# A change to a kernel

A Trainium2 kernel in raw Bass. Each change is traced through the code before it is run; then its result is given, and at the end why.

## The inputs

From the reference program:

~~~python
D_MODEL = 1024
BATCH = 1
SEQ = 1024
DEPTH = 1
PLE_DIM = 256
GRID_W = 64
H_DIFF = 4
DH_DIFF = 64
DV_DIFF = 2 * DH_DIFF
H_NA = 8
DH_NA = 64
WIN_R = 8
WIN_C = 16
N_BUCKETS = 32
MAX_DIST = 128
Q_BLOCK = 128
W_A = H_DIFF * DV_DIFF
W_B = H_NA * DH_NA
D_MIX = W_A + W_B
SPLITS = (
    2 * H_DIFF * DH_DIFF,
    2 * H_DIFF * DH_DIFF,
    W_A,
    W_A,
    W_B,
    W_B,
    W_B,
    W_B,
)
D_IN = sum(SPLITS)
EPS = 1e-6
NEG = -1e30
_first_inputs = first_inputs
_narrow_inputs = first_inputs
DEPTH_2 = 2
SSM_GROUP = 16
N_GROUPS = D_MODEL // SSM_GROUP
SSM_STATE = 64
DT_MIN = 1e-3
DT_MAX = 1e-1
N_HEADS = 8
QK_NOPE = 128
QK_ROPE = 64
V_HEAD = 128
Q_LORA = 384
KV_LORA = 256
ROPE_THETA = 10000.0
SM_SCALE = (QK_NOPE + QK_ROPE) ** -0.5
NEG_INF = -1e30
D_FF = 4 * D_MODEL
N_A_LAYERS = DEPTH_2 // 2
N_B_LAYERS = DEPTH_2 - N_A_LAYERS
DN_ALPHA = (2 * DEPTH_2) ** 0.25
DN_BETA = (8 * DEPTH_2) ** -0.25
LN_EPS = 1e-5
RMS_EPS = 1e-6
_drawn_inputs = setup_inputs
def setup_inputs(seed=0):
    out = dict(first_inputs(seed))
    for name, value in second_inputs(seed + 1).items():
        if name != "x":
            out[name + "_2"] = value
    return out
def setup_inputs(seed=0):
    import zlib
    import numpy as np
    out = dict(_drawn_inputs(seed))
    spreads = {}
    factors = {'ssm_lam_re_2': 8.0,
     'ssm_lam_im_2': 2.829,
     'ssm_log_dt_2': 2.872,
     'ssm_b_re_2': 3.937,
     'ssm_b_im_2': 3.941,
     'ssm_c_re_2': 4.003,
     'ssm_c_im_2': 3.935,
     'kv_norm_g_2': 8.0,
     'q_norm_g_2': 8.0}
    for name, (base, spread) in spreads.items():
        noise = np.random.default_rng([zlib.crc32(name.encode()), seed]).standard_normal(out[name].shape)
        drawn = base * np.exp(spread * noise) if base else spread * noise
        out[name] = __import__('jax').numpy.asarray(drawn.astype(out[name].dtype))
    for name, factor in factors.items():
        out[name] = (out[name] * factor).astype(out[name].dtype)
    return out
~~~

## The kernel

This version passes the check below. Parts that the changes do not touch are left out, as marked.

~~~python
from contextlib import ExitStack
import numpy as np
import concourse.bass as bass
from concourse import mybir
F32 = mybir.dt.float32
F32R = mybir.dt.float32r
I32 = mybir.dt.int32
ALU = mybir.AluOpType
ACT = mybir.ActivationFunctionType
AX_X = mybir.AxisListType.X
P = 128
SEQ = 1024
D = 1024
NT = SEQ // P
KT = D // P
# ... lines 16 to 241 left out
class Mixers:
    LOWS = (-14, 72, 88)
    def __init__(self, nc, chip, io):
# ... lines 245 to 253 left out
        self.s = at("scores", 104, [P, 2, 2, SEQ])
# ... lines 255 to 281 left out
        self.xgain = at("xgain", 136, [P, D])
        self.xjunk = at("xjunk", 140, [P, D])
        self.hot = at("onehot", 152, [32, 2048])
        self.bvec = at("bvec", 160, [H_DIFF, 2048])
        self.table = at("t5table", 168, [32, H_DIFF])
        self.lamv = at("lamv", 169, [1, 4, DH])
        self.prod = at("lamprod", 170, [1, 2, DH])
        self.lsum = at("lamsum", 171, [1, 2])
        self.lexp = at("lamexp", 171.25, [1, 2])
        self.lrow = at("lamrow", 171.5, [1, 1])
        self.onerow = at("onerow", 172, [1, P])
        self.wide = at("rpbwide", 198.5, [H_NA * 15, 127])
UNITS = [(kind, n) for n in range(4) for kind in "DN"]
REACH = {0: (0, 4, 6), 1: (0, 4, 4), 6: (4, 4, 2), 7: (4, 4, 0)}
def grid_keys(t):
    return REACH.get(t, (t - 2, 5, None))
def column_block(u):
    kind, n = UNITS[u]
    return n if kind == "D" else H_DIFF + n
def stage_mixers(nc, chip, io, ws, x1, x_rows):
    m = Mixers(nc, chip, io)
    NU, STEPS = len(UNITS), NT * len(UNITS)
    x_tok = io["x"].rearrange("(j p) d -> p j d", p=P)
    w_in = io["w_in"].rearrange("(k p) n -> p k n", p=P)
    ROUNDS = [((0,), j) for j in range(NT)] + [((1,), j) for j in range(4)] + [((1, 2), j) for j in range(4, NT)]
    for u in range(NU - 1):
        for t in range(NT):
# ... lines 309 to 315 stand in the diff
        u, i = a // NT, a % NT
        return u, (i if u == 0 else (i + 4) % NT)
    def head_taken(a):
        u, j = head_tile(a)
        r, = (r for r, (cs, tile) in enumerate(ROUNDS) if 2 * u in cs and tile == j)
        return TAKEN[r] + 1 + sorted(ROUNDS[r][0]).index(2 * u)
    def head_rows(u, j):
        return m.qkn_odd[:, j - 4, :] if j >= 4 and u % 2 else m.qkn[:, j, :]
    def chunk_rows(c, k):
        return m.w[c % 3].at(slice(None), k, slice(None))
    def pair_rows(cs, k):
        a, b = sorted(c % 3 for c in cs)
        hi = m.win_hi[:, 16 * a + k:16 * b + k + 1:16 * (b - a), :]
        first, last = (Mixers.LOWS[n] - Mixers.LOWS[0] + k for n in (a, b))
        return Pair(hi, m.win_lo[:, first:last + 1:last - first, :])
    def banked(cs, c):
        part = sorted(x % 3 for x in cs).index(c % 3)
        return chip.ps[:, 6, part * CH:(part + 1) * CH]
    def kind_of(g):
        return UNITS[g // NT][0] if g < STEPS else None
    def dense_before(g):
        return sum(kind_of(e) == "D" for e in range(g))
    def grids_before(g):
        return g - dense_before(g)
    def heads_made(u, q):
        return sum(UNITS[e][0] == "N" for e in range(u)) * 2 + q + 1
    def gate_bank(u):
        return 6 if u == NU - 1 else 4
    def out_rows(u, q):
        rows = chip.ps[:, 4, :] if UNITS[u][0] == "D" else m.yu[:, 4 * q:4 * q + 4, :].rearrange("p n i -> p (n i)")
# ... lines 346 to 348 left out
    with ExitStack() as ctx:
# ... lines 350 to 355 left out
        (s_whi, s_split, s_p, s_pe, s_sq, s_red, s_rp, s_qn, s_qt, s_qh, s_ql) = sems(
            nc, ctx, "mxp", "whi split p pe sq red rp qn qt qh ql")
        (s_strip, s_edge, s_mask, s_maskd, s_colm, s_sc, s_add, s_nm, s_exp, s_dn, s_r, s_a, s_t, s_ta, s_td, s_o,
# ... lines 359 to 372 left out
        def columns(c):
            kind, n = UNITS[c // 2]
# ... lines 375 to 377 left out
        def _(sp):
            def weights(c):
                if c >= 2 * NU:
# ... lines 381 to 432 left out
            for u in range(NU - 1):
# ... lines 434 to 439 left out
                if u < NU - 2:
                    sp.wait_ge(s_add, 2 * (NT * u + NT))
                    (strips if UNITS[u][0] == "D" else edges)(UNITS[u][1] + 1)
            sp.wait_ge(s_p, len(ROUNDS))
            sp.wait_ge(s_split, 8 * NU)
            ws.load(sp, 0, first=True)
            for u in range(NU - 2):
                back(u)
            store(NU - 2)
            back(NU - 2)
            sp.dma_start(x1[:, :, :], x_rows).then_inc(s_x1, 16)
            sp.wait_ge(s_back, 32 * (NU - 1))
            sp.wait_ge(s_x1, 16)
        @block.gpsimd
        def _(pool):
# ... lines 455 to 481 left out
            def gate(u, q):
# ... lines 483 to 485 left out
                if UNITS[u][0] == "D":
# ... lines 487 to 547 left out
            for u in range(NU):
                for t in range(NT):
# ... lines 550 to 552 left out
                    if a < NT * NU:
# ... lines 554 to 556 left out
                    if 4 * (2 * u + 4) + t < 8 * NU:
                        split(4 * (2 * u + 4) + t)
                    if UNITS[u][0] == "D" and t in (4, 5):
                        grid_bias(UNITS[u][1], t - 4)
                    if u == NU - 1 and t == 2:
                        pool.wait_ge(s_out, NT * (NU - 1))
                        ws.do_split(pool, 0, 0)
        @block.tensor
        def _(pe):
            def norm_transposes(j):
                pe.wait_ge(s_xn, j + 1)
                if j >= 2:
                    pe.wait_ge(s_xl, 2 * (j - 1))
                for k in range(KT):
                    last = nc.tensor.transpose(chip.ps[:, 2 * (j % 2) + k // 4, (k % 4) * P:(k % 4 + 1) * P],
                                               m.x[:, j, k * P:k * P + P], chip.ident[:, :])
                    if k % 4 == 3:
                        last.then_inc(s_xt, 1)
            def distance_bias(n):
                nc.tensor.matmul(chip.ps[0:H_DIFF, 4 + n, :], m.table[:, :], m.hot[:, n * HALF:(n + 1) * HALF],
                                 start=True, stop=True).then_inc(s_cm, 1)
            def project(r, ks=range(KT)):
                cs, j = ROUNDS[r]
                if r == 0 or cs != ROUNDS[r - 1][0]:
                    pe.wait_ge(s_split, 4 * (max(cs) + 1))
                if cs == (0,):
                    pe.wait_ge(s_xl, 2 * (j + 1))
                pe.wait_ge(s_pe, TAKEN[r])
                if len(cs) == 2:
                    out, rows = chip.ps[:, 6, :].rearrange("p (a n) -> p a n", a=2), pair_rows
                else:
                    out, rows = chip.ps[:, 6, 0:CH], lambda cs, k: chunk_rows(cs[0], k)
                for k in ks:
                    last = mm3(nc, out, m.xt.at(slice(None), k, slice(j * P, j * P + P)), rows(cs, k), k == 0, k == KT - 1)
                if ks[-1] == KT - 1:
# ... lines 592 to 597 stand in the diff
                                                   head_rows(u, 4 * (a % 2) + j)[:, (a // 2) * P:(a // 2 + 1) * P],
                                                   chip.ident[:, :])
                    last.then_inc(s_qt, 1)
            passes = ((m.qk.hi, m.qk.hi), (m.qk.hi, m.qk.lo), (m.qk.lo, m.qk.hi))
            def scores(g):
                u, t = g // NT, g % NT
                if t == 0:
                    pe.wait_ge(s_ql, 4 * (u + 1))
                pe.wait_ge(s_add, 2 * g)
                if kind_of(g) == "D":
                    parts = [(h * HALF, HALF, h) for h in range(2)]
                    first = 0
                else:
                    first, n, _ = grid_keys(t)
                    parts = [(0, HALF, 0), (HALF, P, 1)][:1 + (n == 5)]
                for c0, w, h in parts:
                    for n, (q, k) in enumerate(passes):
                        for c in range(2):
                            rows = slice(DH * c, DH * c + DH)
                            last = nc.tensor.matmul(chip.ps[:, 2 * c + h, 0:w], q[rows, 0, t * P:(t + 1) * P],
                                                    k[rows, 1, first * P + c0:first * P + c0 + w], start=n == 0, stop=n == 2)
                            if n == 2 and h == parts[-1][2]:
                                last.then_inc(s_sc, 1)
            def out_taken(u, q):
                if UNITS[u][0] == "D":
                    pe.wait_ge(s_yl, 2 * u + q + 1)
                else:
                    pe.wait_ge(s_yg, heads_made(u, q))
            def transposes(g):
                u, t = g // NT, g % NT
                pe.wait_ge(s_ta, g)
                pe.wait_ge(s_td, g)
                if t == 2 and u:
                    out_taken(u - 1, 1)
                if t == 5 and u < NU - 1:
                    out_taken(u, 0)
                if t >= 6 and u < NU - 1:
# ... lines 635 to 640 left out
                    pe.wait_ge(s_nr, 2 * grids_before(g) + 2)
                    blocks = [(4 + n // 4, n % 4, p[:, n // 4, (n % 4) * P:(n % 4 + 1) * P]) for n in range(8)]
                    if grid_keys(t)[1] == 5:
                        pe.wait_ge(s_out, g)
                        for e in range(2):
                            nc.tensor.transpose(chip.ps[:, 7, e * P:(e + 1) * P], p[:, e, HALF:HALF + P], chip.ident[:, :])
                for bank, n, src in blocks:
                    last = nc.tensor.transpose(chip.ps[:, bank, n * P:(n + 1) * P], src, chip.ident[:, :])
                    if n == 3:
                        last.then_inc(s_t, 1)
            def values(g):
                u, t = g // NT, g % NT
                pe.wait_ge(s_ta, g + 1)
                pe.wait_ge(s_td, g + 1)
                pe.wait_ge(s_out, g)
                if t == 0:
                    pe.wait_ge(s_pe, TAKEN[PROLOGUE + NT * u])
                if kind_of(g) == "D":
                    for n in range(8):
                        last = nc.tensor.matmul(chip.ps[:, 7, 0:P], m.at[:, g % 2, n * P:(n + 1) * P],
                                                m.vz[:, u % 2, n, 0:P], start=n == 0, stop=n == 7)
                else:
                    first, n, _ = grid_keys(t)
                    for b in range(n):
                        for e in range(2):
                            rows = slice(e * DH, (e + 1) * DH)
                            last = nc.tensor.matmul(chip.ps[rows, 7, 0:P], m.vz[:, u % 2, first + b, rows],
# ... lines 668 to 679 stand in the diff
                    src = m.yu[:, 4 * q + n, :] if UNITS[u][0] == "D" else m.vz[:, u % 2, 4 * q + n, P:2 * P]
                    last = nc.tensor.transpose(chip.ps[:, gate_bank(u), n * P:(n + 1) * P], src, chip.ident[:, :])
                last.then_inc(s_yt, 1)
            def keep_going(t, count):
                if t == 0:
                    pe.wait_ge(s_pe, 2 * NT * NU)
                if t == 5:
                    pe.wait_ge(s_yg, heads_made(NU - 1, 0))
                stay_awake(nc, chip, 6, count)
            def begin_output(j):
                if j == 0:
                    pe.wait_ge(s_add, 2 * NT * NU)
                    pe.wait_ge(s_back, 32 * (NU - 1))
                    pe.wait_ge(ws.split, 1)
                for i, k in enumerate(column_block(u) for u in range(NU - 1)):
                    mm3(nc, chip.ps[:, j, 0:CH], m.yt.at(slice(None), k, slice(j * P, j * P + P)),
                        ws.bufs[0].at(slice(None), k, slice(None)), i == 0, False)
            pe.wait_ge(s_ident, 1)
            stay_awake(nc, chip, 7, 24)
            norm_transposes(0)
            pe.wait_ge(s_load, 32)
            for n in range(4):
                distance_bias(n)
            pe.wait_ge(s_bv, 4)
            project(0)
            norm_transposes(1)
            norm_transposes(2)
            project(1)
            norm_transposes(3)
            for j in range(2, NT):
                project(j)
                if j + 2 < NT:
                    norm_transposes(j + 2)
                if j == 7:
                    pe.wait_ge(s_const, 2)
                    pe.wait_ge(s_v, 4)
                    nc.tensor.matmul(chip.ps[:, 7, 0:1], m.onerow[:, :], m.lrow[:, :], start=True, stop=True).then_inc(s_cm, 1)
            for n in range(NT, 2 * NT):
                project(n)
                if n == NT + 2:
                    head_transposes(0, (0, 1))
                if n == NT + 4:
                    pe.wait_ge(s_ql, 2)
                    head_transposes(0, (2, 3))
                if n >= NT + 6:
                    scores(n - NT - 6)
            for u in range(NU):
                for t in range(NT):
                    g = NT * u + t
                    more = u < NU - 1
                    if not more and t < 7:
                        keep_going(t, 3)
# ... lines 732 to 765 stand in the diff
            begin_output(3)
        @block.scalar
        def _(act):
            def row_squares(j):
                act.wait_ge(s_xin[j], 16)
                if j:
                    act.wait_ge(s_xs, j)
                nc.scalar.activation(m.xjunk[:, :], m.x[:, j, :], ACT.Square, scale=D ** -0.5,
                                     accum_out=m.ssx[:, j:j + 1]).then_inc(s_xs, 1)
            def norm_hi(j):
                for h in range(2):
                    act.wait_ge(s_xt, 2 * j + h + 1)
                    nc.scalar.activation(m.xt.hi[:, 4 * h:4 * h + 4, j * P:(j + 1) * P],
                                         chip.ps[:, 2 * (j % 2) + h, :].rearrange("p (k c) -> p k c", k=4),
                                         ACT.Copy).then_inc(s_xh, 1)
            def taken(r):
                cs, j = ROUNDS[r]
                act.wait_ge(s_p, r + 1)
                for c in sorted(cs):
                    src = banked(cs, c) if len(cs) == 2 else chip.ps[:, 6, 0:CH]
                    (values_taken if c % 2 else heads_taken)(c // 2, j, src)
            def values_taken(u, j, src):
                if u == 0 and j == 0:
                    act.wait_ge(s_bst, 16)
                if u >= 2 and j % 4 == 0:
                    if j == 0:
                        act.wait_ge(s_o, NT * (u - 1))
                    if UNITS[u][0] == "D":
# ... lines 794 to 796 left out
                nc.scalar.activation(m.vz[:, u % 2, j, :], src, ACT.Copy).then_inc(s_pe, 1)
            def heads_taken(u, j, src):
# ... lines 799 to 807 left out
                nc.scalar.activation(head_rows(u, j), src, ACT.Copy).then_inc(s_pe, 1)
            def head_hi(u, a):
                gain = m.gains[:, 2 * (UNITS[u][0] == "N") + a // 2:2 * (UNITS[u][0] == "N") + a // 2 + 1]
                act.wait_ge(s_qt, 4 * u + a + 1)
                nc.scalar.activation(m.qk.hi[:, a // 2, (a % 2) * HALF:(a % 2 + 1) * HALF], chip.ps[:, 4 + a % 2, :],
                                     ACT.Copy, scale=gain).then_inc(s_qh, 1)
            def expo(g, c):
                w = SEQ if kind_of(g) == "D" else grid_keys(g % NT)[1] * P
                act.wait_ge(s_nm, 2 * g + c + 1)
                nc.scalar.activation(m.s[:, g % 2, c, 0:w], m.s[:, g % 2, c, 0:w], ACT.Exp, bias=m.mx[:, g % 2, c:c + 1],
                                     accum_out=m.z[:, g % 2, c:c + 1]).then_inc(s_exp, 1)
            def down(g):
                if kind_of(g) == "D":
                    act.wait_ge(s_exp, 2 * g + 1)
                    nc.scalar.activation(m.s[:, g % 2, 0, :], m.s[:, g % 2, 0, :], ACT.Copy, scale=DOWN).then_inc(s_dn, 1)
            def evacuate(g):
                dense, five = kind_of(g) == "D", grid_keys(g % NT)[1] == 5
# ... lines 825 to 827 left out
                last = nc.scalar.activation(m.at[:, g % 2 if dense else 0, 0:HALF], chip.ps[:, 4, :], ACT.Copy)
                if not dense and five:
                    last = nc.scalar.activation(m.at[:, :, HALF:HALF + P],
                                                chip.ps[:, 7, 0:2 * P].rearrange("p (e n) -> p e n", e=2), ACT.Copy)
                last.then_inc(s_ta, 1)
            def squares(g):
                if kind_of(g) == "D":
                    act.wait_ge(s_o, g + 1)
                    nc.scalar.activation(m.at[:, g % 2, 0:P], chip.ps[:, 7, 0:P], ACT.Square, scale=m.r[:, g % 2, 0:1],
                                         accum_out=m.ss[:, g % 2, :]).then_inc(s_ss, 1)
            def out_hi(u, q):
                if UNITS[u][0] == "D":
                    act.wait_ge(s_yt, 2 * u + q + 1)
                else:
                    act.wait_ge(s_yg, heads_made(u, q))
                if u < NU - 1:
                    if q == 0 and u:
                        act.wait_ge(s_yd, 32 * u)
                    dst = m.yst.hi[:, :]
                else:
                    dst = m.yt.hi[:, column_block(u), :]
                nc.scalar.activation(token_cols(dst, q), out_rows(u, q), ACT.Copy).then_inc(s_yh, 1)
# ... lines 850 to 857 left out
            taken(0)
# ... lines 859 to 861 left out
            taken(1)
            norm_hi(3)
            act.wait_ge(s_v, 2)
            nc.scalar.activation(m.lexp[:, :], m.lsum[:, :], ACT.Exp).then_inc(s_e, 1)
            for j in range(2, NT):
                taken(j)
                if j + 2 < NT:
                    norm_hi(j + 2)
                if j + 4 < NT:
                    row_squares(j + 4)
            act.wait_ge(s_gs, 3)
            for n in range(NT, 2 * NT):
                taken(n)
                if n in (NT + 2, NT + 4):
                    head_hi(0, n - NT - 2)
                    head_hi(0, n - NT - 1)
                if n == NT + 6:
                    expo(0, 0)
                    down(0)
            expo(0, 1)
            expo(1, 0)
            down(1)
            expo(1, 1)
            for u in range(NU):
                for t in range(NT):
                    g = NT * u + t
                    more = u < NU - 1
                    evacuate(g)
# ... lines 890 to 923 stand in the diff
            def normalise(j):
                dve.wait_ge(s_xp, j + 1)
                nc.vector.scalar_tensor_tensor(m.x[:, j, :], m.x[:, j, :], m.rx[:, j:j + 1], m.xgain[:, :],
                                               ALU.mult, ALU.mult).then_inc(s_xn, 1)
            def norm_lo(j):
                for h in range(2):
                    dve.wait_ge(s_xh, 2 * j + h + 1)
                    hi, lo = (t[:, 4 * h:4 * h + 4, j * P:(j + 1) * P] for t in (m.xt.hi, m.xt.lo))
                    nc.vector.tensor_tensor(lo, chip.ps[:, 2 * (j % 2) + h, :].rearrange("p (k c) -> p k c", k=4), f32(hi),
                                            ALU.subtract).then_inc(s_xl, 1)
            def distance_bias(n):
                dve.wait_ge(s_cm, n + 1)
                nc.vector.tensor_copy(m.bvec[:, n * HALF:(n + 1) * HALF], chip.ps[0:H_DIFF, 4 + n, :]).then_inc(s_bv, 1)
            def head_sums(a):
                dve.wait_ge(s_sq, a + 1)
                if a >= 2:
                    dve.wait_ge(s_rp, a - 1)
                nc.vector.reduce_sum(m.ss4[:, a % 2, :], m.sq[:, a % 2, :, :], axis=AX_X).then_inc(s_red, 1)
            def head_scale(a):
                dve.wait_ge(s_rp, a + 1)
                dve.wait_ge(s_pe, head_taken(a))
                t = head_rows(*head_tile(a)).rearrange("p (h d) -> p h d", d=DH)
                nc.vector.tensor_tensor(t, t, m.rq[:, a % 2, :].unsqueeze(2).to_broadcast([P, 4, DH]), ALU.mult).then_inc(s_qn, 1)
            def head_lo(u, a):
                gain = m.gains[:, 2 * (UNITS[u][0] == "N") + a // 2:2 * (UNITS[u][0] == "N") + a // 2 + 1]
                dve.wait_ge(s_qh, 4 * u + a + 1)
                hi, lo = (t[:, a // 2, (a % 2) * HALF:(a % 2 + 1) * HALF] for t in (m.qk.hi, m.qk.lo))
                nc.vector.scalar_tensor_tensor(lo, chip.ps[:, 4 + a % 2, :], gain, f32(hi), ALU.mult,
                                               ALU.subtract).then_inc(s_ql, 1)
            def biased(g, heads=(0, 1)):
                u, t = g // NT, g % NT
                dense, n = kind_of(g) == "D", UNITS[u][1]
                first, blocks, row = grid_keys(t)
                w = SEQ if dense else blocks * P
                if t == 0:
                    if dense:
                        dve.wait_ge(s_strip, 16 * (n + 1))
                    else:
                        dve.wait_ge(s_maskd, 6 * n + 6)
                for c in heads:
                    if dense:
                        bias = m.strip[:, (7 - t) * P:(7 - t) * P + SEQ]
                    elif row is None:
                        bias = m.inner[:, c, :]
                    else:
                        bias = m.edge[:, c, row * GRID_W:row * GRID_W + w]
                    dve.wait_ge(s_sc, 2 * g + c + 1)
                    nc.vector.tensor_tensor_reduce(
                        m.s[:, g % 2, c, 0:w], chip.ps[:, 2 * c:2 * c + 2, :].rearrange("p a n -> p (a n)")[:, 0:w],
                        bias, 1.0, NEG if dense else 2 * NEG, ALU.add, ALU.max, m.mx[:, g % 2, c:c + 1]).then_inc(s_add, 1)
                    dve.wait_ge(s_add, 2 * g + c + 1)
                    nc.vector.tensor_scalar(m.mx[:, g % 2, c:c + 1], m.mx[:, g % 2, c:c + 1], -1.0, None,
                                            ALU.mult).then_inc(s_nm, 1)
# ... lines 977 to 999 left out
            def evacuate(g):
                dve.wait_ge(s_t, 2 * g + 2)
                dst = m.at[:, g % 2, HALF:SEQ] if kind_of(g) == "D" else m.at[:, 1, 0:HALF]
                nc.vector.tensor_copy(dst, chip.ps[:, 5, :]).then_inc(s_td, 1)
            def variance(g):
                d = dense_before(g)
                dve.wait_ge(s_ss, d + 1)
                nc.vector.tensor_scalar(m.rs[:, g % 2, 0:1], m.ss[:, g % 2, :], 1.0 / P, EPS * DOWN * DOWN,
                                        ALU.mult, ALU.add).then_inc(s_var, 1)
                nc.vector.tensor_scalar(m.rs[:, g % 2, 1:2], m.ss[:, g % 2, :], SUM_LIMIT, None, ALU.is_le).then_inc(s_var, 1)
            def finish(g):
                u, t = g // NT, g % NT
                if t % 4 == 0 and u:
                    if UNITS[u - 1][0] == "D":
# ... lines 1014 to 1025 left out
            def gated(u, q):
                if UNITS[u][0] == "N":
# ... lines 1028 to 1031 left out
            def out_lo(u, q):
                dve.wait_ge(s_yh, 2 * u + q + 1)
                pair = (m.yst.hi[:, :], m.yst.lo[:, :]) if u < NU - 1 else (
                    m.yt.hi[:, column_block(u), :], m.yt.lo[:, column_block(u), :])
                hi, lo = (token_cols(t, q) for t in pair)
                nc.vector.tensor_tensor(lo, out_rows(u, q), f32(hi), ALU.subtract).then_inc(s_yl, 1)
# ... lines 1038 to 1048 left out
            head_scale(0)
# ... lines 1050 to 1057 left out
            head_scale(1)
            for j in range(2, NT):
# ... lines 1060 to 1064 left out
                head_scale(j)
# ... lines 1066 to 1068 left out
                    dve.wait_ge(s_v, 3)
                    nc.vector.tensor_scalar(m.lrow[:, :], m.lrow[:, :], -LAM_INIT, DOWN, ALU.add, ALU.mult).then_inc(s_v, 1)
            dve.wait_ge(s_cm, 5)
            nc.vector.tensor_copy(chip.lamneg[:, :], chip.ps[:, 7, 0:1]).then_inc(s_v, 1)
            dve.wait_ge(s_v, 5)
            for a in range(4):
                head_lo(0, a)
            head_sums(NT)
            head_sums(NT + 1)
            head_scale(NT)
            head_sums(NT + 2)
            head_scale(NT + 1)
            biased(0)
            head_scale(NT + 2)
            combine(0)
            biased(1)
            for u in range(NU):
                dense = UNITS[u][0] == "D"
                for t in range(NT):
                    g, a = NT * u + t, NT * (u + 1) + t + 3
                    more = u < NU - 1
                    if not dense and g and (more or t in (0, 7)):
                        finish(g - 1)
                    if a < NT * NU:
                        head_sums(a)
                    if more and t == 7:
                        biased(g + 1)
# ... lines 1096 to 1134 stand in the diff
    return m.yt
def product_stream(nc, chip, tag, w, raw, order, first, second, third):
    w_v = w.rearrange("(k p) n -> p k n", p=P)
    size = 4 * KT * CH // KB
    ws = Stream(nc, chip, None, tag + "w", (raw, first, second, third), KT, CH,
                lambda raw, n: [(raw[:, :, :], w_v[:, :, order[n] * CH:(order[n] + 1) * CH])])
    both, bufs = [], []
    for part in range(2):
        a, c = (at[part] if isinstance(at, tuple) else at + size * part for at in (first, third))
        low, last = min(a, c), abs(a - c) // size
        span = chip.at(f"{tag}w_span{part}", low, [P, last + 1, KT, CH], F32R)
        both.append(span[:, 0:last + 1:last, :, :].rearrange("p a k n -> p k a n"))
        bufs.append([span[:, (at - low) // size, :, :] for at in (a, c)])
    ws.bufs[0], ws.bufs[2] = (Pair(bufs[0][n], bufs[1][n]) for n in range(2))
    ws.both = Pair(*both)
    return ws
class Ready:
    def __init__(self, loads, splits, first_half, second_half):
        self.loads, self.splits, self.halves = loads, splits, (first_half, second_half)
def wait_all(eng, waits):
    for sem, value in waits:
        eng.wait_ge(sem, value)
class Product:
    CHUNKS = D // CH
    WIDE = 2
    def __init__(self, nc, chip, tag, ws, rows, x, x_scale, norm, ready):
        self.nc, self.chip, self.ws, self.rows, self.x, self.x_scale, self.norm = nc, chip, ws, rows, x, x_scale, norm
# ... lines 1162 to 1186 left out
    def pe(self, pe):
        ps, norm = self.chip.ps, self.norm
        for n in range(2):
            pe.wait_ge(self.ws.split, n + 1)
            for j in range(NT):
                if n:
                    pe.wait_ge(self.added, j + 1)
                elif j % 4 == 0:
# ... lines 1195 to 1327 left out
def stage_mixer_product(nc, chip, io, ws, yt, x, xt, pt, t, then):
# ... lines 1329 to 1332 left out
    with ExitStack() as ctx:
# ... lines 1334 to 1377 left out
        def _(pe):
# ... lines 1379 to 1403 left out
            for u in range(narrow):
# ... lines 1405 to 1409 left out
                blocks = (column_block(len(UNITS) - 1),) if u < 4 else range(KT)
# ... lines 1411 to 1481 left out
        def _(dve):
# ... lines 1483 to 1505 left out
            def turn():
                if tiles[0] > narrow + lows[0] + 1 or (tiles[0] == narrow + NT and lows[0] < NT):
                    low_parts()
                elif embedded[0] < 4 and tiles[0] == (12, 13, 15, 16)[embedded[0]]:
                    embedding_low()
                elif tiles[0] < narrow + NT:
# ... lines 1512 to 2115 left out
class TermWeights:
    TERMS = 7
    STEPS = 11
# ... lines 2119 to 2168 left out
def stage_mlp(nc, block, chip, tag, product, w1, w2, xt, x, at1, at2, norm, store=None, latent=None, heads=None):
# ... lines 2170 to 2174 left out
    with ExitStack() as ctx:
# ... lines 2176 to 2292 left out
        def _(pe):
# ... lines 2294 to 2380 left out
            for j in range(4):
                pe.wait_ge(norm.lo, 2 * j + 2)
                latent.project(pe, j)
# ... lines 2384 to 2388 left out
            latent.project(pe, 4)
            norm.turn(pe, 6)
            latent.project(pe, 5)
# ... lines 2392 to 2395 left out
            latent.project(pe, 6)
            latent.turn(pe, 2)
            latent.turn(pe, 3)
            latent.project(pe, 7)
# ... lines 2400 to 2411 left out
        def _(act):
# ... lines 2413 to 2469 left out
            latent.squares(act, 0, 0)
            norm.scale(act, 2)
            latent.scale(act, 0, 0)
            latent.squares(act, 0, 1)
# ... lines 2474 to 2477 left out
            for j in range(1, NT):
                latent.squares(act, j, 0)
# ... lines 2480 to 2482 left out
                latent.squares(act, j, 1)
# ... lines 2484 to 2634 left out
class Latents:
# ... lines 2636 to 2717 left out
    def project(self, pe, j):
        for m in range(2):
            width = (KV_LORA + ROPE, Q_LORA)[m]
            if j:
                pe.wait_ge(self.scaled[m], j)
                if m == 0:
                    pe.wait_ge(self.rt_done, 4 * j)
            else:
                pe.wait_ge(self.split, (m + 1) * (KT // 2))
            for k in range(KT):
                last = mm3(self.nc, self.chip.ps[:, 2 + m, 0:width], self.rows.at(slice(None), k, slice(j * P, j * P + P)),
                           self.w[m].at(slice(None), k, slice(None)), k == 0, k == KT - 1)
            last.then_inc(self.made[m], 1)
    def squares(self, act, j, m):
        w = self.WIDTH[m]
        act.wait_ge(self.made[m], j + 1)
        self.nc.scalar.activation(self.c[m][:, j, :], self.chip.ps[:, 2 + m, 0:w], ACT.Square,
                                  accum_out=self.var[:, j, m:m + 1]).then_inc(self.squared[m], 1)
# ... lines 2736 to 2881 left out
def stage_attention(nc, block, chip, io, latent, heads, ot, product):
    KQ, KV = Q_LORA // P, KV_LORA // P
    cqt, kropet, wp = latent.cqt, latent.kropet, heads.w
    with ExitStack() as ctx:
        (s_k, s_kh, s_kl, s_rope, s_parts, s_nope, s_qh, s_ql, s_fd, s_rh, s_rl, s_v, s_vd, s_sc, s_mx, s_nm, s_ex,
         s_inv, s_t, s_ta, s_td, s_o, s_rows, s_ot, s_oh, s_ol, s_mask, s_round) = sems(
# ... lines 2888 to 2904 left out
        values = ValueWeights(nc, chip, io, 124)
# ... lines 2906 to 2916 left out
        def _(sp):
            sp.wait_ge(latent.turned, NT)
            values.load(sp, 0)
            for h in range(1, N_HEADS):
                sp.wait_ge(s_nope, 2 * h)
                heads.load(sp, h)
                if h % 2:
                    sp.wait_ge(s_v, 2 * (h + 1))
                    if h + 1 < N_HEADS:
                        values.load(sp, (h + 1) // 2)
# ... lines 2927 to 2931 left out
        def _(pool):
# ... lines 2933 to 2937 left out
            values.do_split(pool, 0)
            for h in range(1, N_HEADS):
                heads.do_split(pool, h)
                if h % 2 and h + 1 < N_HEADS:
                    values.do_split(pool, (h + 1) // 2)
            product.ws.do_split(pool, 0, 0)
        @block.tensor
        def _(pe):
            pe.sem_inc(s_ol, NT)
            def project(bank, w, rows_of, parts_of, half):
                for k in range(parts_of):
                    last = mm3(nc, chip.ps[:, bank, :], w(k), rows_of.at(slice(None), k, cols(half)), k == 0, k == parts_of - 1)
                return last
            def keys(h, half):
                pe.wait_ge(heads.split, 2 * h + 1)
                last = project(half, lambda k: wp[0].at(slice(None), k, slice(None)), ckvt, KV, half)
                last.then_inc(s_k, 1)
            def rope(h, half):
                pe.wait_ge(heads.split, 2 * h + 2)
                last = project(4 + half, lambda k: wp[1].at(slice(None), k, slice(NOPE, NOPE + P)), cqt, KQ, half)
                last.then_inc(s_rope, 1)
            def nope(h, half):
                last = project(2 + half, lambda k: wp[1].at(slice(None), k, slice(0, NOPE)), cqt, KQ, half)
# ... lines 2961 to 2964 left out
            def value_tiles(p, half):
                pe.wait_ge(values.split, p + 1)
                for t in range(4 * half, 4 * half + 4):
                    for k in range(KV):
                        last = mm3(nc, chip.ps[:, VALUE_BANK[t // 2], (t % 2) * 2 * P:(t % 2 + 1) * 2 * P],
                                   ckvt.at(slice(None), k, slice(t * P, t * P + P)), values.at(k), k == 0, k == KV - 1)
                    if t % 2:
                        last.then_inc(s_v, 1)
            def scores(h, t):
                w = (t + 1) * P
                for c0 in range(0, w, HALF):
                    n = min(HALF, w - c0)
                    out = chip.ps[:, 2 * (t % 2) + c0 // HALF, 0:n]
                    own = c0 + n == w
                    mm3(nc, out, qt.at(slice(None), slice(t * P, t * P + P)), kt.at(slice(None), slice(c0, c0 + n)), True, False)
                    nc.tensor.matmul(out, qrt[:, t * P:t * P + P], kropet.hi[:, 0, c0:c0 + n], start=False, stop=False)
                    last = nc.tensor.matmul(out, qrt[:, t * P:t * P + P], kropet.lo[:, 0, c0:c0 + n],
                                            start=False, stop=not own)
                    if own:
                        last = nc.tensor.matmul(out[:, n - P:n], ident_r[:, :], mask_r[:, :], start=False, stop=True)
                last.then_inc(s_sc, 1)
# ... lines 2986 to 2997 left out
            for h in range(N_HEADS):
# ... lines 2999 to 3011 left out
                scores(h, 0)
                scores(h, 1)
# ... lines 3014 to 3017 left out
                for t in range(NT):
# ... lines 3019 to 3028 left out
                    if t + 2 < NT:
                        scores(h, t + 2)
                    elif h + 1 < N_HEADS:
# ... lines 3032 to 3039 left out
                    pe.wait_ge(s_ta, h * NT + t + 1)
                    if t >= 4:
                        pe.wait_ge(s_td, h * 4 + t - 3)
# ... lines 3043 to 3050 left out
        def _(act):
# ... lines 3052 to 3064 left out
            def expo(h, t):
                act.wait_ge(s_nm, h * NT + t + 1)
                nc.scalar.activation(s[:, t % 2, 0:(t + 1) * P], wide(t), ACT.Exp, bias=mx[:, t % 2:t % 2 + 1],
                                     accum_out=z[:, t % 2:t % 2 + 1]).then_inc(s_ex, 1)
# ... lines 3069 to 3072 left out
            for h in range(N_HEADS):
# ... lines 3074 to 3076 left out
                expo(h, 0)
                expo(h, 1)
                rope_high(h, 1)
                for t in range(NT):
                    w = min(t + 1, 4) * P
                    act.wait_ge(s_t, h * NT + t + 1)
                    nc.scalar.activation(pt[:, t % 2, 0:w], chip.ps[:, 4, 0:w], ACT.Copy).then_inc(s_ta, 1)
                    if t:
                        high_part(h, t - 1)
                    if t + 2 < NT:
                        expo(h, t + 2)
# ... lines 3088 to 3091 left out
        def _(dve):
# ... lines 3093 to 3128 left out
            for h in range(N_HEADS):
# ... lines 3130 to 3144 left out
                for t in range(NT):
# ... lines 3146 to 3149 left out
                    if t >= 4:
                        dve.wait_ge(s_t, h * NT + t + 1)
                        nc.vector.tensor_copy(pt[:, t % 2, HALF:(t + 1) * P], chip.ps[:, 5, 0:(t - 3) * P]).then_inc(s_td, 1)
# ... lines 3153 to 3164 left out
def build(nc, io):
    with ExitStack() as ctx:
# ... lines 3167 to 3186 left out
        def normed(tag, name, layer, **more):
            return RowNorm(nc, chip, tag, io[f"{name}_g_2"][layer], io[f"{name}_b_2"][layer], x, **more)
        ht = chip.pair("h1t", 0, [P, KT, SEQ])
        product = Product(nc, chip, "so", so, gt, x, ALPHA, normed("n6", "ln_mix", 0, dst=ht), gated)
        after = chip.pair("h2t", 0, [P, KT, SEQ])
# ... lines 3192 to 3252 left out
~~~

## The check

Each version is built for the chip and then run in the instruction-level simulator with its race detector on. The run must end, and the outputs must be finite and agree with the reference within bounds. A version can fail by a data race, a semaphore race, a deadlock, NaN or inf, wrong values, a read of memory that it has not written, or a refusal by the build. The simulator fills memory that was never written with NaN and refuses most reads of bytes that still belong to an earlier tile. The race detector takes semaphore waits and drains, with what follows from them, as order. Queue order serves between TensorE's matmuls and transposes, except in the row-tile case below; on another engine it does not order a compute instruction's write after an earlier compute instruction's read, whatever the distance. It also counts as data races, when nothing orders them, two engines on one PSUM bank and 32-partition quadrant, reads included; two matmuls from different row tiles of one tiling mode into one bank and quadrant; and two Pool instructions in which different Q7 cores both read or both write the same 16 partitions, the cores being counted from each operand's start partition. A wait on an engine's compute instruction covers its earlier compute instructions. Most reads of SBUF or PSUM bytes last written under another tensor's name are refused, padding included.

## Change 1, to the kernel above

~~~diff
--- before.py
+++ after.py
@@ -309,7 +309,7 @@
             pair = (2 * u + 2, 2 * u + 3) if t < 4 else (2 * u + 3, 2 * u + 4)
             ROUNDS.append((tuple(c for c in pair if c < 2 * NU), t))
     TAKEN = [sum(len(cs) for cs, _ in ROUNDS[:r]) for r in range(len(ROUNDS) + 1)]
-    PROLOGUE = 2 * NT
+    PROLOGUE, FIRST = 2 * NT, 5
     def last_round(c):
         return max(r for r, (cs, _) in enumerate(ROUNDS) if c in cs)
     def head_tile(a):
@@ -592,6 +592,9 @@
                     last.then_inc(s_p, 1)
             def head_transposes(u, groups):
                 pe.wait_ge(s_qn, NT * (u + 1))
+                if u:
+                    pe.wait_ge(s_ta, NT * (u - 1) + 6 + groups[0] // 2)
+                    pe.wait_ge(s_td, NT * (u - 1) + 6 + groups[0] // 2)
                 for a in groups:
                     for j in range(4):
                         last = nc.tensor.transpose(chip.ps[:, 4 + a % 2, j * P:(j + 1) * P],
@@ -668,12 +671,12 @@
                                                     m.at[:, e, b * P:(b + 1) * P], start=b == 0, stop=b == n - 1)
                 last.then_inc(s_o, 1)
             def out_transposes(u, q):
+                if u < NU - 1:
+                    pe.wait_ge(s_ta, NT * u + 5 + 5 * q)
                 if UNITS[u][0] == "D":
                     pe.wait_ge(s_out, NT * u + 4 * q + 4)
                 else:
                     pe.wait_ge(s_gate, 2 * u + q + 1)
-                    if u < NU - 1:
-                        pe.wait_ge(s_ta, NT * u + 5 + 5 * q)
                     if u == NU - 1 and q:
                         pe.wait_ge(s_yg, heads_made(u, 0))
                 for n in range(4):
@@ -732,34 +735,34 @@
                     elif not more:
                         begin_output(0)
                     transposes(g)
-                    if more:
-                        project(PROLOGUE + g, range(KT // 2))
                     if t < 6:
                         scores(g + 2)
                     if more:
+                        project(PROLOGUE + g, range(0, FIRST))
                         if t == 7:
-                            scores(g + 1)
-                        project(PROLOGUE + g, range(KT // 2, KT))
+                            scores(g + 2)
                     elif t < 6:
                         keep_going(t, 2)
                     elif t == 7:
                         begin_output(1)
-                    if t == 1 and u and UNITS[u - 1][0] == "N":
+                    if t == 1 and u and (more or UNITS[u - 1][0] == "N"):
                         out_transposes(u - 1, 1)
-                    if t == 4 and UNITS[u][0] == "N":
-                        out_transposes(u, 0)
-                    values(g)
-                    if t == 1 and u and UNITS[u - 1][0] == "D":
-                        out_transposes(u - 1, 1)
-                    if t == 4 and UNITS[u][0] == "D":
+                    if t == 4 and (more or UNITS[u][0] == "N"):
                         out_transposes(u, 0)
                     if more and t == 5:
                         head_transposes(u + 1, (0, 1))
                     if more and t == 6:
                         pe.wait_ge(s_ql, 4 * (u + 1) + 2)
                         head_transposes(u + 1, (2, 3))
-                    if more and t == 7:
-                        scores(g + 2)
+                    values(g)
+                    if not more and t == 1 and UNITS[u - 1][0] == "D":
+                        out_transposes(u - 1, 1)
+                    if not more and t == 4 and UNITS[u][0] == "D":
+                        out_transposes(u, 0)
+                    if more:
+                        project(PROLOGUE + g, range(FIRST, KT))
+                        if t == 6:
+                            scores(g + 2)
                     if t == 6 and not more:
                         out_transposes(u, 1)
             begin_output(2)
@@ -890,34 +893,37 @@
                     if t == 0:
                         act.wait_ge(s_gate, 2 * u)
                         nc.scalar.activation(m.sig[:, :, :], m.vz[:, u % 2, :, P:2 * P], ACT.Sigmoid).then_inc(s_sig, 1)
-                    if t < 7:
-                        if t == 1 and u and UNITS[u - 1][0] == "D":
-                            out_hi(u - 1, 1)
-                        if t == 4 and UNITS[u][0] == "D":
-                            out_hi(u, 0)
-                        if t < 6:
+                    if not more and t == 1 and UNITS[u - 1][0] == "D":
+                        out_hi(u - 1, 1)
+                    if not more and t == 4 and UNITS[u][0] == "D":
+                        out_hi(u, 0)
+                    if t < 6:
+                        expo(g + 2, 0)
+                        down(g + 2)
+                        expo(g + 2, 1)
+                    if more and t == 7:
+                        expo(g + 1, 0)
+                        down(g + 1)
+                        expo(g + 1, 1)
+                    if more and t == 1 and u and UNITS[u - 1][0] == "D":
+                        out_hi(u - 1, 1)
+                    if more and t == 4 and UNITS[u][0] == "D":
+                        out_hi(u, 0)
+                    if more and t in (5, 6):
+                        head_hi(u + 1, 2 * (t - 5))
+                        head_hi(u + 1, 2 * (t - 5) + 1)
+                    if more or t < 7:
+                        squares(g)
+                    if t == 1 and u and UNITS[u - 1][0] == "N":
+                        out_hi(u - 1, 1)
+                    if t == 4 and UNITS[u][0] == "N":
+                        out_hi(u, 0)
+                    if more:
+                        taken(PROLOGUE + g)
+                        if t == 7:
                             expo(g + 2, 0)
                             down(g + 2)
                             expo(g + 2, 1)
-                        if more:
-                            taken(PROLOGUE + g)
-                        squares(g)
-                        if more and t in (5, 6):
-                            head_hi(u + 1, 2 * (t - 5))
-                            head_hi(u + 1, 2 * (t - 5) + 1)
-                        if t == 1 and u and UNITS[u - 1][0] == "N":
-                            out_hi(u - 1, 1)
-                        if t == 4 and UNITS[u][0] == "N":
-                            out_hi(u, 0)
-                    elif more:
-                        expo(g + 1, 0)
-                        down(g + 1)
-                        expo(g + 1, 1)
-                        taken(PROLOGUE + g)
-                        squares(g)
-                        expo(g + 2, 0)
-                        down(g + 2)
-                        expo(g + 2, 1)
             out_hi(NU - 1, 1)
         @block.vector
         def _(dve):
@@ -1096,39 +1102,33 @@
                     evacuate(g)
                     if dense and g:
                         finish(g - 1)
+                    if t < 6 and more:
+                        biased(g + 2)
                     if kind_of(g + 1) == "D":
                         combine(g + 1)
                     elif kind_of(g + 1) == "N":
                         scale_rows(g + 1)
-                    if t < 6 and more:
-                        biased(g + 2)
                     if t < 6 and not more:
                         biased(g + 2, (0,))
                         finish(g)
                         biased(g + 2, (1,))
+                    if a < NT * NU:
+                        head_scale(a)
                     if t == 1 and u:
                         if dense:
                             gated(u - 1, 1)
-                        else:
-                            out_lo(u - 1, 1)
+                        out_lo(u - 1, 1)
                     if t == 4:
-                        if dense:
-                            out_lo(u, 0)
-                        else:
+                        if not dense:
                             gated(u, 0)
-                    if a < NT * NU:
-                        head_scale(a)
-                    if dense:
-                        variance(g)
-                    if t == 1 and u and dense:
-                        out_lo(u - 1, 1)
-                    if t == 4 and not dense:
                         out_lo(u, 0)
                     if more and t in (5, 6):
                         head_lo(u + 1, 2 * (t - 5))
                         head_lo(u + 1, 2 * (t - 5) + 1)
                     if more and t == 7:
                         biased(g + 2)
+                    if dense:
+                        variance(g)
             finish(STEPS - 1)
             gated(NU - 1, 1)
             out_lo(NU - 1, 1)
~~~

### Trace

1. Hunks in order.
 - Constants: `FIRST = 5` splits `project`'s k range as 0..4 and 5..7 (was 0..3, 4..7).
 - `head_transposes`: for u>0, new waits on `s_ta` and `s_td` before banks 4 and 5 are written.
 - `out_transposes`: the `s_ta` wait, formerly for N units only, now covers both kinds (bank 4).
 - PE loop: `scores(g+2)` before `project`; out and head transposes before `values(g)`; rest of `project` after `values`; next unit's first `scores` at the end of t=6.
 - ACT loop: `head_hi`, D `out_hi` and `squares` now before `taken`.
 - DVE loop: `biased(g+2)` before `combine`/`scale_rows`; `head_scale` before `gated`/`out_lo`; `variance` last.

2. `project` in two parts. `range(0, 5)` ends at k=4, so `if ks[-1] == KT - 1` is false; `range(5, 8)` ends at 7 and increments `s_p` once. start is on k=0 only, stop on k=7. Between the parts PE writes bank 7 (`values`), 4 and 5 (transposes), 0..3 (`scores` at t=7). The Trainium skill's PSUM page says a first matmul clears bits only over its own bank and quadrants, so bank 6's partial sum survives. `keep_going` writes bank 6 only when `not more`, when no project is open. The repeated `pe.wait_ge(s_pe, TAKEN[r])` was already satisfied by the first part. Closed.

3. Are banks 4 and 5 free for the earlier head transposes? They were protected by `values(g)`'s waits on `s_ta`, `s_td` ≥ g+1. `head_transposes(u+1, ...)` at t=5 waits for 8u+6+0, which is evacuate(8u+5) on both engines; at t=6, groups[0]//2 = 1 gives 8u+7, evacuate(8u+6). Each evacuate increments once per g, so these equal g+1.

4. Bank 4 for `out_transposes`. At t=4, q=0: `s_ta` ≥ 8u+5, evacuate(8u+4) done. At t=1, q=1 of the previous unit u': 8u'+10, evacuate(8(u'+1)+1) done. DVE's evacuate reads bank 5 only. Readers of the result: `out_hi` after `s_yt`, then `out_lo` after `s_yh` for D; for N, `gated` writes `yu`, which `out_rows` reads. PE reuses bank 4 in `transposes` at t=2 and t=5 behind `out_taken`. No two engines are loose on the bank.

5. Can `out_transposes` for D before `values(g)` block? It waits `s_out` ≥ 8u+4, finish(8u+3). In dense step 8u+4 DVE runs `evacuate(g)`, then `finish(g - 1)`; evacuate needs only transposes(g), issued earlier on PE. For q=1 in the N unit, finish(8u'+7) stands at the beginning of N step 0. Both come without values(g).

6. `scores` at t=6: scores(8u+8) waits `s_ql` ≥ 4(u+2) and `s_add` ≥ 16u+16. The latter is biased(8u+7), issued in DVE step t=5. The former is head_lo(u+1, 3) in DVE step t=6, fed by `head_hi` in ACT step t=6 and by `head_transposes(u+1,(2,3))`, ahead on PE; that needs `s_ql` ≥ 4(u+1)+2 from DVE t=5. No cycle. At t=7 scores(8u+9) waits `s_add` ≥ 2g+4: biased(g+1), at the beginning of DVE step 7, before evacuate. Scores still appear in order 8u+8, 8u+9.
 The overwritten `m.qk` was last read by scores(8u+7), issued at t=5 before `head_transposes`; head_hi's `s_qt` wait covers it.

7. `biased(g+2)` before `combine(g+1)`: does it overwrite live data? It writes `m.s` and `m.mx` in slot g%2. transposes(g) is finished because `dve.wait_ge(s_t, 2 * g + 2)` in evacuate(g) precedes it; transposes(g) in turn uses rows prepared in step g-1, after expo(g). So expo(g)'s reads of `mx` precede it too. combine(g+1) uses the other slot. The bodies of combine, scale_rows and Pool's share are left out.
 Its score input: scores(g+2) follows transposes(g) on PE and needs only biased(g+1). It closes for t=0, t=3 and t=5 alike.

8. `taken` last on ACT. DVE's `head_sums(a)` and `head_scale(a)` in step g: a = 8(u+1)+t+3. At t=1, i=4, tile 0 of chunk 2u+2, taken in round PROLOGUE+8u, step g-1; at t=5, a is unit u+2, i=0, tile 4, round t=4, again g-1; t=0 gives tile 7 from the last step of unit u-1. So for `head_sums(a)` and `head_scale(a)` DVE step g needs ACT's `taken` of step g-1, never that of step g. ACT taken(g-1) needs `s_p`, after values(g-1), which needs `s_td` ≥ g and `s_out` ≥ g-1, both from DVE step g-1 or earlier. The wait graph moves forward in g.

9. `squares(g)` before `taken`: it waits `s_o` ≥ g+1; values(g) precedes project's second part on PE, so the orders match. It overwrites `m.at[:, g%2, 0:P]` after values(g) has read it. At a D→N boundary g-1 is odd, and DVE's evacuate writes `m.at[:, 1, 0:HALF]`; variance(g-1) with its `s_ss` wait still ends the earlier DVE step, so this write follows squares(g-1).

10. `variance` last. At t=7 it follows biased(g+2), whose scores PE issues before values(g); no dependence on variance. At t=1 dense it follows `out_lo(u-1,1)`, which needs ACT out_hi, after squares(g), which needs values(g), which needs `s_out` ≥ g from finish(g-1), already issued. Overwriting `rs[g%2]` after finish(g-2) is ordered through values(g)'s `s_out` wait, `s_o`, and `s_ss`.
 Might Pool demand variance before `s_rp`? head_scale preceded variance formerly as well, so that pair's order is unchanged; Pool's body is left out.

11. `gated` then immediately `out_lo` on N at t=4: ACT's step has evacuate, expo(g+2), empty squares, `out_hi(u, 0)` waiting `s_yg`. DVE supplies biased(g+2) and gated(u,0) before out_lo. At t=1 dense the same holds with squares(g) in between, handled in step 10.

12. Last unit, u=7, N, `not more`. PE keeps out_transposes(6,1) after values at t=1, with new wait `s_ta` ≥ 58, evacuate(57), already required by values(57). ACT does out_hi(6,1) before expo; DVE's out_lo(6,1) follows. `gate_bank(7)` is 6, no new wait. `squares` is a no-op for N. Order is sound.

13. Reused values: chunk 2u+3 tile 0 overwrites `vz[(u+1)%2]` behind `act.wait_ge(s_o, NT * (u - 1))`, intact. Head rows of unit u+2, tiles 4..7, written at t=4..7, go to the buffer of the other parity from unit u+1's, so the t=5,6 transposes read intact rows. Lines 799 to 807 are left out.

14. Weighing: no fault was found in the printed lines. The riskiest new access is head_transposes writing banks 4 and 5 ahead of values(g); the added `s_ta`/`s_td` waits at 8u+6 and 8u+7 close it. Residual risk lies in unprinted Pool ordering. The forecast is a pass.

Verdict before the run: it passes the check (chance of passing: 83 in 100).

### Result

The version failed with a data race.

~~~text
RaceCondition: Single-core race (core 0)
READ(vz_30_78) without proper synchronization with prior op WRITE(vz_30_78) which is Activation instruction #133, but this READ is only synchronized with Activation instructions through #131.
Prior Instruction I-6146 : ACT Activation wait:S[mxp_p]>=24 out=[dt.float32@vz_30_78_set+3840:[[4096, 128], [1, 256]]] in=[dt.float32@banks_set+3072:[[4096, 128], [1, 256]], 0, 1, 0] func=ActivationFunctionType.Copy  update:S[mxp_pe]++1
Current Instruction I-6158 : ACT Activation wait:S[mxy_gate]>=2 out=[dt.float32@zsig_31_79_set:[[1024, 128], [1, 1024]]] in=[dt.float32@vz_30_78_set+2176:[[4096, 128], [256, 8], [1, 128]], 0, 1, 0] func=ActivationFunctionType.Sigmoid  update:S[mxy_sig]++1
~~~

## Trying a fix

The write, `s_p` at 24, is `values_taken(1, 7)` in `taken(23)`: offset 3840 is 2048 + 7 * 256, tile 7 of `vz[:, 1]`. The read is unit 1's `Sigmoid` at t=0, over all eight tiles from 2176. Both are on ACT, whose queue order is no completion. Formerly `squares(7)` followed `taken(23)`: `variance(7)`'s wait on `s_ss` covered the write, then `biased(9)` and `expo(9)`'s wait on `s_nm` brought that back to ACT. The change put `taken(PROLOGUE + g)` after `squares(g)` and `variance(g)` after `biased(g + 2)`, so the later waits stop at instruction 131. Step 9 checked only `at` and `ss`. The `Sigmoid` needs a wait on `s_pe` at TAKEN[PROLOGUE + NT * u], 36 for u=1, the count `values` uses at t=0. Placed there it keeps the new order and serves every unit. No second printed reader shows the slip.

~~~diff
--- before.py
+++ after.py
@@ -893,4 +893,5 @@
                     if t == 0:
                         act.wait_ge(s_gate, 2 * u)
+                        act.wait_ge(s_pe, TAKEN[PROLOGUE + NT * u])
                         nc.scalar.activation(m.sig[:, :, :], m.vz[:, u % 2, :, P:2 * P], ACT.Sigmoid).then_inc(s_sig, 1)
                     if not more and t == 1 and UNITS[u - 1][0] == "D":
~~~

All counted increments come from ACT copies issued before the `Sigmoid`, so the wait cannot deadlock, and the next `s_pe` increment is issued after it. For u=7 the index is 72, the last entry of `TAKEN`. The wait covers all eight tiles in every unit. The remaining risk is another ordering that leaned on `squares` following `taken`, or on `combine` preceding `biased`, in unprinted lines of `heads_taken`, `evacuate` or Pool. The printed chains close, so a pass is likelier. Chance of passing: 80 in 100.

The patched version passed the check.

The run confirms that the added wait closes the reported race, with no deadlock and no second fault; the patched version was not run on a chip. It is a cure and keeps the new order. On D units, where `down` already brings the order back, the wait is redundant. The cause's "Step 9 checked only `at` and `ss`" is wrong: that step also compared the PE order, and it named `s_ss` only as a wait.

## Why change 1 failed

The rule comes from the message and the check: the detector takes waits as order, and ACT queue order did not count for a read after a write.

The old protection hung on two placements, and the change moved both: `squares` went before `taken`, and `variance` went behind `biased(g + 2)`. D units keep cover, because `down(g + 2)` waits on `s_exp` from an `expo` issued after `taken`. The fault is at a D to N turn.

Harm on a chip is unclear: the Trainium skill's VectorE page measures stale same-engine reads for adjacent instructions, removed by one intervening DVE op, and here several ACT instructions intervene.

The trace in hindsight. Step 9 went wrong. It passed "`squares(g)` before `taken`" on the PE order and the overwrite of `m.at`, assuming that nothing rested on `squares` following `taken`. Step 10 saw `variance` move behind `biased(g+2)` and said "no dependence on variance", which is true for deadlock but overlooks a completion that travelled that way. For `vz`, step 13 checked only the overwrite behind `s_o`; no step visited the Sigmoid that reads it. Step 1 also misread a move: D `out_hi` already stood before `taken` and only went behind `expo`, while N `out_hi` is the one that moved ahead of `taken`.

The printed code pointed to the gap, though the body of `scale_rows`, most of Pool's `gate` and lines 825 to 827 of ACT's `evacuate` are left out, so the links through them are inferred. The Sigmoid's own wait is only on `s_gate`, `2 * u`. From `taken(23)` onward, the waits on `s_nm` for `expo(9, ·)` and on `s_t` for evacuate(8) likely lead back through DVE and PE to `s_exp` of step 8 and earlier, before the write. `squares` and `down` are both gated on `kind_of(g) == "D"`, so the N unit had to be traced separately.

The recounted numbers of steps 3, 4, 6, 8 and 12 hold.

To carry over. When instructions of one engine other than TensorE are reordered, look at each read of bytes that the same engine wrote earlier, and at each write of bytes that it read or wrote earlier, and find the wait chain that returned the completion of the earlier access; an increment moved before that access, or its waiter moved later on another engine, can cut it.
